# A change to a kernel

A Trainium2 kernel in raw Bass. Each change is traced through the code before it is run; then its result is given, and at the end why.

## The inputs

From the reference program:

~~~python
D_MODEL = 1024
BATCH = 1
SEQ = 128
DEPTH = 1
DEC_BATCH = 1
DEC_SEQ = 512
PAST_LEN = 256
GRID_W = 64
D_ATTN = D_MODEL // 2
HEAD_DIM = 64
N_HEADS_A = D_ATTN // HEAD_DIM
WIN_ROWS = 8
WIN_COLS = 16
D_POOL = D_MODEL // 4
POOL_WINDOWS = (2, 4, 8, 16)
POOL_GROUP_DIM = D_POOL // len(POOL_WINDOWS)
D_CONV = D_MODEL // 4
CONV_WIDTH = 31
D_MIX = D_ATTN + D_POOL + D_CONV
D_IN = 3 * D_ATTN + D_POOL + 2 * D_CONV
N_EXPERTS = 16
N_GROUPS = 4
EXPERTS_PER_GROUP = N_EXPERTS // N_GROUPS
TOP_K = 2
D_FF = 512
EPS = 1e-6
kernel_name = "hybrid_natten_pool_conformer_moe_diffusion_step"
_drawn_inputs = setup_inputs
def setup_inputs(seed: int = 0) -> dict:
    key = jax.random.key(seed)
    ks = jax.random.split(key, 32)
    def nrm(k, shape, s):
        return jax.random.normal(k, shape, jnp.float32) * s
    return {
        "x_prompt": nrm(ks[0], (BATCH, SEQ, D_MODEL), 1.0),
        "x_sample": nrm(ks[1], (DEC_BATCH, DEC_SEQ, D_MODEL), 1.0),
        "cache_k": nrm(ks[2], (DEC_BATCH, DEPTH, PAST_LEN, N_HEADS_A, HEAD_DIM), 1.0),
        "cache_v": nrm(ks[3], (DEC_BATCH, DEPTH, PAST_LEN, N_HEADS_A, HEAD_DIM), 1.0),
        "c": nrm(ks[4], (DEC_BATCH, D_MODEL), 1.0),
        "c_ctx": nrm(ks[5], (D_MODEL,), 1.0),
        "w_ada": nrm(ks[6], (DEPTH, D_MODEL, 6 * D_MODEL), 0.5 * D_MODEL ** -0.5),
        "b_ada": nrm(ks[7], (DEPTH, 6 * D_MODEL), 0.02),
        "norm1_g": 1.0 + nrm(ks[8], (DEPTH, D_MODEL), 0.1),
        "norm2_g": 1.0 + nrm(ks[9], (DEPTH, D_MODEL), 0.1),
        "w_in": nrm(ks[10], (DEPTH, D_MODEL, D_IN), D_MODEL ** -0.5),
        "w_out": nrm(ks[11], (DEPTH, D_MIX, D_MODEL), D_MIX ** -0.5),
        "rpb": nrm(ks[12], (DEPTH, N_HEADS_A, 2 * WIN_ROWS - 1, 2 * WIN_COLS - 1), 0.1),
        "pool_w": nrm(ks[13], (DEPTH, len(POOL_WINDOWS), POOL_GROUP_DIM, POOL_GROUP_DIM), POOL_GROUP_DIM ** -0.5),
        "pool_scale": 1.0 + nrm(ks[14], (DEPTH, D_POOL), 0.1),
        "conv_w": nrm(ks[15], (DEPTH, CONV_WIDTH, D_CONV), CONV_WIDTH ** -0.5),
        "conv_b": nrm(ks[16], (DEPTH, D_CONV), 0.02),
        "conv_ln_g": 1.0 + nrm(ks[17], (DEPTH, D_CONV), 0.1),
        "conv_ln_b": nrm(ks[18], (DEPTH, D_CONV), 0.02),
        "conv_pw_w": nrm(ks[19], (DEPTH, D_CONV, D_CONV), D_CONV ** -0.5),
        "conv_pw_b": nrm(ks[20], (DEPTH, D_CONV), 0.02),
        "w_router": nrm(ks[21], (D_MODEL, N_EXPERTS), D_MODEL ** -0.5),
        "b_router": nrm(ks[22], (N_EXPERTS,), 0.01),
        "moe_w_gate": nrm(ks[23], (DEPTH, N_EXPERTS, D_MODEL, D_FF), D_MODEL ** -0.5),
        "moe_w_up": nrm(ks[24], (DEPTH, N_EXPERTS, D_MODEL, D_FF), D_MODEL ** -0.5),
        "moe_w_down": nrm(ks[25], (DEPTH, N_EXPERTS, D_FF, D_MODEL), D_FF ** -0.5),
        "final_g": 1.0 + nrm(ks[26], (D_MODEL,), 0.1),
    }
def setup_inputs(seed=0):
    import zlib
    import numpy as np
    out = dict(_drawn_inputs(seed))
    spreads = {}
    factors = {'cache_k': 3.01,
     'rpb': 8.0,
     'pool_scale': 2.688,
     'conv_b': 6.061,
     'conv_ln_g': 2.879,
     'conv_ln_b': 6.258,
     'conv_pw_b': 8.0}
    for name, (base, spread) in spreads.items():
        noise = np.random.default_rng([zlib.crc32(name.encode()), seed]).standard_normal(out[name].shape)
        drawn = base * np.exp(spread * noise) if base else spread * noise
        out[name] = __import__('jax').numpy.asarray(drawn.astype(out[name].dtype))
    for name, factor in factors.items():
        out[name] = (out[name] * factor).astype(out[name].dtype)
    return out
~~~

## The kernel

This version passes the check below. Parts that the changes do not touch are left out, as marked.

~~~python
from contextlib import ExitStack
import numpy as np
import concourse.bass as bass
from concourse import mybir
from concourse.alu_op_type import AluOpType as ALU
ACT = mybir.ActivationFunctionType
F32 = mybir.dt.float32
U32 = mybir.dt.uint32
I32 = mybir.dt.int32
AX = mybir.AxisListType
P = 128
D = 1024
KD = D // P
NCTX = 128
NLAT = 512
NTOK = NLAT + NCTX
TT = NTOK // P
ROWS, COLS = 8, 64
G, GC = 8, 8
H, DH = 8, 64
DA = H * DH
PAST = 256
WR, WC = 8, 16
NE, NG, EPG = 16, 4, 4
DFF = 512
FC = DFF // P
TAPS = 31
HALO = TAPS // 2
EPS = 1e-6
NEG = -1e30
PADP = 8
LP = NLAT + 2 * PADP + NCTX + 2 * PADP
LC = NLAT + 2 * HALO + NCTX + 2 * HALO
CTXP = NLAT + 2 * PADP
CTXC = NLAT + 2 * HALO
NACC = LC - 2 * HALO
CAP = [P] * 6 + [96] * 6 + [64] * 4
EXTRA = 32
WIDE = 2
VISIT = [0, 1, 12, 2, 6, 7, 13, 3, 8, 9, 14, 4, 10, 11, 15, 5]
def most_overflow():
    left, n = 2 * NTOK, 0
    for least in sorted(c + 1 + EXTRA * (p == WIDE) for p, c in enumerate(CAP)) + [P] * (2 * NTOK // P):
        if left < least:
            return n
        left, n = left - least, n + 1
MAXOV = most_overflow()
MAXOV += MAXOV % 2
NT = NE + MAXOV + 2
# ... lines 50 to 56 stand in the diff
CO, _o = {}, 0
for _n, _w in CW:
    CO[_n] = (_o, _o + _w)
    _o += _w
CWID = _o
VR = [("c_ctx", 8), ("c", 8), ("norm1_g", 8), ("b_ada", 48)]
VR2 = [("norm2_g", 8), ("pool_scale", 2), ("conv_b", 2), ("conv_ln_g", 2), ("conv_ln_b", 2), ("conv_pw_b", 2)]
VO, _o = {}, 0
for _n, _w in VR:
    VO[_n] = (_o, _w)
    _o += _w
NVEC = _o
_o = 2 * TAPS
for _n, _w in VR2:
    VO[_n] = (_o, _w)
    _o += _w
NCW = _o
def shape_constants():
    c = np.zeros((P, CWID), np.float32)
    def put(name, v):
        c[:, CO[name][0]:CO[name][1]] = v
    p = np.arange(P)
    put("ident", np.eye(P))
    put("tri", p[:, None] < p[None, :])
    put("ones", 1.0)
    put("iota", p[None, :])
    put("tok", p[:, None] + P * np.arange(TT)[None, :])
    put("tie", (np.arange(4)[None, :] < np.arange(4)[:, None]).reshape(1, 16))
    e = np.ones((P, 2, 2, 8))
    w_of = np.array([[2, 4], [8, 16]])
    for ch in range(2):
        for half in range(2):
            w = w_of[ch, half]
            for i in range(8):
                e[64 * half:64 * half + 64, ch, 0, i] = w / min(w, i + w // 2)
                e[64 * half:64 * half + 64, ch, 1, i] = w / min(w, 8 - i + w // 2)
    put("edge", e.reshape(P, 32))
    put("invw", 1.0 / w_of.T[p // 64])
    put("cols2", 0.0)
    put("fold", p[:, None] % 32 == np.arange(16)[None, :])
    put("thr", P * np.arange(8)[None, :])
    gq, qc = p // 64, p % 64 // 8
    k = np.arange(256)
    gk, kc = k // 64, k % 64 // 8
    m = np.zeros((P, 3, 256))
    for v, t in enumerate((0, 1, 3)):
        qcol = (2 * t + gq) * 8 + qc
        kcol = (2 * t - 1 + gk) * 8 + kc
        cs = np.clip(qcol - WC // 2, 0, COLS - WC)
        ok = (kcol[None] >= cs[:, None]) & (kcol[None] < cs[:, None] + WC) & (kcol[None] >= 0) & (kcol[None] < COLS)
        m[:, v] = np.where(ok, 0.0, NEG)
    put("mask", m.reshape(P, 768))
    return c
def fill_plan(evacuation):
    plan = [(("vec",), "D")]
    turned = [(("xT", i, h), "AD"[h]) for i in range(TT) for h in range(2)]
    plan += turned[0:6] + [(("ada", 0), "A")] + turned[6:] + [(("adT", 0), "A"), (("ada", 2), "A"), (("adT", 2), "A")]
    plan += [(("cw",), "D")]
    for j in (1, 3):
        plan += [(("ada", j), "A"), (("adT", j), "A")]
    plan += [(("pa", m), "A") for m in range(4)] + [(("pac",), "A"), (("ada", 4), "A")]
    plan += [(("g", m), "A") for m in range(2)] + [(("gc",), "A"), (("adT", 4), "A"), (("ada", 5), "A")]
    plan += [(("q", m), "A") for m in range(4)] + [(("qc",), "A"), (("adT", 5), "A"), (("ada", 6), "A")]
    plan += [(("ck", i), "A") for i in range(2)]
    plan += [(("k", m), "A") for m in range(4)] + [(("kc",), "A"), (("adT", 6), "A"), (("ada", 7), "A")]
    plan += [(("mu",), "D"), (("muc",), "D")]
    plan += [(("v", m), "A") for m in range(2)] + [(("var",), "D"), (("varc",), "D")]
    plan += [(("v", m), "A") for m in range(2, 4)] + [(("vc",), "A"), (("adT", 7), "A"), (("ada", 8), "A")]
    plan += [(("ko",), "A"), (("pl", 0), "A"), (("pl", 1), "A"), (("plc",), "A"), (("adT", 8), "A")]
    for j in range(STEPS):
        scores = [(("S", 2 * j + u), "A") for u in range(2) if j < PAIRS]
        turned = [(("PT", 2 * j - 2 + u), "A") for u in range(2) if 1 <= j < PAIRS + 1]
        others = [(key, "D" if key[0] in ("Sc", "wo") else "A") for key in BESIDE.get(j, ())]
        plan += turned + scores + others if evacuation or j >= PAIRS else scores + turned + others
        if j >= 5 and j % 4 == 1:
            plan.append((("R", j // 4 - 1), "D"))
    plan += [(("PTc", 0), "A"), (("PTc", 1), "A"), (("wo", 0, 1), "D"), (("wo", 1, 0), "D"), (("aT", 4), "A")]
    for i in range(1, TT + LAG):
        if 1 < i < TT:
            plan.append((("wo", i, 0), "D"))
# ... lines 137 to 174 left out
def build(nc, t):
# ... lines 176 to 180 left out
    bank = [ctx.enter_context(nc.psum_tensor(f"bank{i}", [P, 512], F32)) for i in range(8)]
# ... lines 182 to 188 left out
    vecT = sb("vecT", [P, NVEC])
    cwT = sb("cwT", [P, NCW])
    cond = sb("cond", [P, KD, 32])
    adr = sb("adr", [P, P])
    mod = sb("mod", [P, 6, 2, KD])
    poolw = sb("poolw", [P, 2, P])
    pww = sb("pww", [P, 2, 256])
    wrb = sb("wrb", [P, (KD + 1) * NE])
    st = sb("st", [P, 3, 32])
    ss = sb("ss", [P, 3, TT])
    ridx = sb("ridx", [P, NT], U32)
    gi = sb("gi", [P, 2], U32)
    slot_u = sb("slot_u", [P, 2, TT], U32)
    wts = sb("wts", [P, 2, TT])
    oi = sb("oi", [P, 36], I32)
    wr = wrb[:, 0:KD * NE].rearrange("p (k n) -> p k n", k=KD)
    br = wrb[:, KD * NE:]
    def K(name):
        return cst[:, CO[name][0]:CO[name][1]]
    def V(name):
        return (vecT if name in dict(VR) else cwT)[:, VO[name][0]:VO[name][0] + VO[name][1]]
    ident = K("ident")
    hT = ra[:, :].rearrange("p (k n) -> p k n", k=KD)
    bc = ra[:, 0:4096].rearrange("p (b n) -> p b n", b=4)
    cuts, o = [], 0
    for n in (4 * NTOK, 4 * 640, 4 * PAST, 4 * NCTX, 4 * 520, 520, 2 * 520, 512, H * 256, 1024, 2048, 1024):
        cuts.append(rb[:, o:o + n])
        o += n
    assert o <= 16984
    qT, kT, kcT, kpT = (v.rearrange("p (m n) -> p m n", m=4) for v in cuts[0:4])
    vl = cuts[4].rearrange("p (j h e) -> p j h e", j=4, h=H)
    vp = cuts[5].rearrange("p (h e) -> p h e", h=H)
    vc = cuts[6].rearrange("p (j h e) -> p j h e", j=2, h=H)
    at = cuts[7]
    raw = cuts[8].rearrange("p (h r w) -> p h r w", h=H, r=8)
    bm = cuts[9].rearrange("p (b n) -> p b n", b=4)
    pr = cuts[10].rearrange("p (b n) -> p b n", b=4)
    pts = cuts[11].rearrange("p (b n) -> p b n", b=2)
    hT0 = cuts[9].rearrange("p (k n) -> p k n", k=KD)
    ckr = cuts[10][:, 0:1024].rearrange("p (j n) -> p j n", j=2)
    odd = rb[:, 0:12288].rearrange("p (q n) -> p q n", q=3)
    bc2 = rb[:, 12288:14336].rearrange("p (b n) -> p b n", b=2)
    h2 = rb[:, 14336:16384].rearrange("p (b n) -> p b n", b=2)
    rowhot = rb[:, 12288:12288 + 10 * P].rearrange("p (b n) -> p b n", b=10)
    tilehot = rb[:, 13568:13568 + 10 * NT].rearrange("p (b n) -> p b n", b=10)
    firsthot = rb[:, 14100:14110].rearrange("p (a e) -> p a e", e=2)
    before = rb[:, 13568 + 10 * NT:13568 + 10 * NT + (TT + 1) * NE]
    up, s1, s2 = (rc[:, i * 2 * LP:(i + 1) * 2 * LP].rearrange("p (m n) -> p m n", m=2) for i in range(3))
    mT = rc[:, :].rearrange("p (k n) -> p k n", k=KD)
    xn = re[:, 0:2048].rearrange("p (b n) -> p b n", b=2)
    junk = re[:, 2048:3072]
    junk2 = ra[:, 4096:5120]
    e0, e1, e2, e3 = 2 * LC, 2 * LC + 2 * NTOK, 2 * LC + 2 * NTOK + 2 * NACC, 2 * LC + 4 * NTOK + 2 * NACC
    yc = re[:, 0:e0].rearrange("p (m n) -> p m n", m=2)
    sg = re[:, e0:e1].rearrange("p (m n) -> p m n", m=2)
    acc = re[:, e1:e2].rearrange("p (m n) -> p m n", m=2)
    df = re[:, e2:e3].rearrange("p (m n) -> p m n", m=2)
    rs = re[:, 0:NTOK]
    mrow = re[0:48, 5312:5440]
    vrow, cwrow, rprow = re[:, 5000:5128], re[:, 5128:5256], re[:, 5256:5304]
    h2T = re[:, 0:5120].rearrange("p (k n) -> p k n", k=KD)
    xg = rc[:, 0:2048].rearrange("p (b n) -> p b n", b=2)
    xt = rc[:, 2048:4096].rearrange("p (b k n) -> p b k n", b=2, k=KD)
    hid = rc[:, 4096:5120].rearrange("p (b n) -> p b n", b=2)
    yo = re[:, 0:2048].rearrange("p (b n) -> p b n", b=2)
    gs = re[:, 2048:3072].rearrange("p (b n) -> p b n", b=2)
    hidT = re[:, 3072:4096].rearrange("p (b n) -> p b n", b=2)
    wset = [[slots[:, s, :] for s in EVEN], [odd[:, q, :] for q in range(3)]]
    fy = slots[:, :, :].rearrange("p a b -> p (a b)")[:, 0:2 * TT * D].rearrange("p (c k n) -> p c k n", c=TT, k=2)
    xg2 = ra[0:EXTRA, 3072:4096]
    xt2 = ra[:, 4096:4352].rearrange("p (k n) -> p k n", k=KD)
    gs2, hid2, hidT2, yo2 = ra[:, 4352:4480], ra[:, 4480:4608], ra[:, 4608:4736], ra[:, 4736:4992]
    diag = rb[:, 14336:14336 + 2 * TT * P].rearrange("p (k c n) -> p k c n", k=2, c=TT)
    picked = rb[:, 15616:15616 + NTOK]
    ylast = ra[:, 3072:4096]
    pa_, pb_ = ra[:, 4096:4416], ra[:, 4416:4736]
    rw = re[:, 5120:5440]
    S = {n: sem(n) for n in """cst_in rest_in w3_in vec_in cw_in small_in poolw_in cachek_in cachev_in rpb_in rpad_out rwin_out raw_in bc_in bc2_in
        psum_full evac_a evac_d cond_zero cond_ready ssq_ready ms_ready sqrt_ready xn_ready mod_ready h_ready h0_ready
        pads_ready rpad_ready ones_ready tap_done df_ready sq_ready sd_ready yn_ready
# ... lines 269 to 275 stand in the diff
    w_odd = [sem(f"w_odd{i}") for i in range(3)]
    x_in = [sem(f"x_in{i}") for i in range(TT)]
    h2_out = [sem(f"h2_out{i}") for i in range(2)]
    xg_in = [sem(f"xg_in{i}") for i in range(2)]
    y_out = [sem(f"y_out{i}") for i in range(2)]
    fy_in = [sem(f"fy_in{i}") for i in range(TT)]
    def chained(eng, name):
        n = [0]
        def link(ins):
            n[0] += 1
            ins.then_inc(S[name], 1)
            eng.wait_ge(S[name], n[0])
        return link
    def filled(eng, *key):
        eng.wait_ge(S["psum_full"], NTH[key] + 1)
        return bank[BANK[key]]
    def emptied(eng, *key):
        eng.wait_ge(S["evac_a" if WHO[key] == "A" else "evac_d"], TURN[key])
    def group(ap):
        return ap.rearrange("p (r g c) -> p g c r", r=ROWS, g=G)
    def ungroup(ap):
        return ap.rearrange("p (g c r) -> p g c r", r=ROWS, g=G)
    def by_columns(ap, i):
        return ap.rearrange("p k (s r) -> p k r s", r=ROWS)[:, :, 2 * i:2 * i + 2]
    def by_rows(ap, i):
        return ap.rearrange("p m (r i c) -> p i m c r", r=ROWS, i=TT - 1)[:, i]
    def ge(eng, s, n):
        if not (isinstance(n, int) and n <= 0):
            eng.wait_ge(S[s] if isinstance(s, str) else s, n)
    def over_tiles(eng, body, over_body=None):
        for n in range(NE):
            if n == NE - 1:
                eng.wait_ge(S["oi_ready"], 1)
                more = eng.value_load(oi[0:1, 0:1], min_val=0, max_val=MAXOV)
            body(n // 2, n % 2)
        with eng.If(more > 0):
            (over_body or body)(NE // 2, 0)
            with eng.If(more > 1):
                (over_body or body)(NE // 2, 1)
            with eng.If(more > 2):
                with eng.Fori(NE // 2 + 1, NE // 2 + MAXOV // 2) as i:
                    for b in range(2):
                        with eng.If(more > i * 2 + (b - NE)):
                            (over_body or body)(i, b)
                    eng.nop()
    def turn(i, b):
        return 2 * i + b if isinstance(i, int) else NE
    def place(n):
        return VISIT[n] if n < NE else n
    def cap(n):
        return CAP[VISIT[n]] if n < NE else P
    def pieces(n):
        return 0 if n == NE - 1 else {P: 1, 96: 6, 64: 2}[cap(n)]
    def stored(b, n):
        return 16 * sum(pieces(m) for m in range(b, min(n, NE), 2))
    def y_stored(i, b):
        if isinstance(i, int):
            return stored(b, 2 * i + b) + 16 * max(0, i - NE // 2)
        return i * 16 + (stored(b, NE) - 16 * (NE // 2))
    block = ctx.enter_context(nc.Block())
    @block.sync
    def _(sp):
        sp.dma_start(cst[:, 0:P], t["consts"][:, 0:P]).then_inc(S["cst_in"], 16)
        for n, (key, _) in enumerate(LOADS):
            for i in range(TT) if n == 0 else ():
                if i < 4:
                    sp.dma_start(x[:, i, :], t["x_sample"][0, i * P:(i + 1) * P]).then_inc(x_in[i], 16)
                else:
                    sp.dma_start(x[:, 4, :], t["x_prompt"][0]).then_inc(x_in[4], 16)
            if n == 3:
                sp.dma_start(cst[:, P:], t["consts"][:, P:]).then_inc(S["rest_in"], 16)
            if n == 6:
                sp.dma_start(pww[:, :, :], t["conv_pw_w"][0].rearrange("(k p) n -> p k n", p=P)).then_inc(S["small_in"], 16)
                sp.dma_start(wr, t["w_router"].rearrange("(k p) n -> p k n", p=P)).then_inc(S["small_in"], 16)
                sp.dma_start(br, t["b_router"].rearrange("(a n) -> a n", a=1).to_broadcast([P, NE])).then_inc(S["small_in"], 16)
            if n == 7:
                sp.dma_start(ckr[:, :, :], t["cache_k"][0, 0].rearrange("(j p) h e -> p j (h e)", p=P)).then_inc(S["cachek_in"], 16)
                for j in range(2):
                    sp.dma_start(vc[:, j, :, 0:DH], t["cache_v"][0, 0, j * P:(j + 1) * P]).then_inc(S["cachev_in"], 16)
            if BEFORE[n] is not None:
# ... lines 356 to 400 left out
        def store(b, tile):
            sp.wait_ge(S["y_evac_a"], tile + 1)
            sp.wait_ge(S["y_evac_d"], tile + 1)
# ... lines 404 to 465 left out
        for c in range(TT):
            sp.wait_ge(S["out_ready"], c + 1)
            if c < 4:
                sp.dma_start(t["y_sample"][0, c * P:(c + 1) * P], fy[:, c, 1, :]).then_inc(S["out_done"], 16)
            else:
                sp.dma_start(t["y_prompt"][0], fy[:, c, 1, :]).then_inc(S["out_done"], 16)
        sp.wait_ge(S["out_done"], 16 * TT)
    @block.scalar
    def _(act):
        link = chained(act, "act_chain")
# ... lines 476 to 646 left out
        def h2_out_of_psum(i):
            for hf in range(2):
                b = filled(act, "hT", i, hf)
                evac(h2T[:, 4 * hf:4 * hf + 4, i * P:(i + 1) * P], b[:, :].rearrange("p (k n) -> p k n", k=4))
# ... lines 651 to 677 left out
        def tiles(i, b):
# ... lines 679 to 693 left out
            if turn(i, b) == 1:
                act.wait_ge(S["sel_full"], 1)
                sc.activation(picked[:, 0:512], bank[4][:, :], ACT.Copy).then_inc(S["sel_evac_a"], 1)
# ... lines 697 to 703 left out
            if turn(i, b) == NE - 1:
                sc.activation(ylast[:, 0:512], bank[4][:, :], ACT.Copy).then_inc(S["y_evac_a"], 1)
                act.wait_ge(S["y_full"], 2 * NE)
                sc.activation(ylast[:, 512:D], bank[5][:, :], ACT.Copy).then_inc(S["y_evac_d"], 1)
            else:
                sc.activation(yo[:, b, 0:w], bank[4][:, 0:w], ACT.Copy).then_inc(S["y_evac_a"], 1)
# ... lines 710 to 717 left out
        for d in range(TT):
            act.wait_ge(S["x2_ready"], d + 1)
            sc.activation(fy[:, d, 1, :], x[:, d, :], ACT.Square, accum_out=ss[:, 0, d:d + 1]).then_inc(S["ssq3_ready"], 1)
            act.wait_ge(S["ms3_ready"], d + 1)
            sc.activation(ss[:, 1, d:d + 1], ss[:, 0, d:d + 1], ACT.Sqrt).then_inc(S["sqrt3_ready"], 1)
    @block.vector
    def _(dve):
        link = chained(dve, "dve_chain")
# ... lines 726 to 811 left out
            emptied(dve, "S", 8 * tile + 7)
# ... lines 813 to 836 left out
        def add_mixed(i, hf):
            if (i, hf) == (0, 0):
                dve.wait_ge(S["bc_in"], 16 * 4)
            b = filled(dve, "wo", i, hf)
            cols = slice(512 * hf, 512 * hf + 512)
            link(v.tensor_tensor(b[:, :], b[:, :], bc[:, 0 if i < 4 else 1, cols], ALU.mult))
            v.tensor_tensor(x[:, i, cols], x[:, i, cols], b[:, :], ALU.add).then_inc(S["evac_d"], 1)
# ... lines 844 to 859 left out
        for i in range(TT):
# ... lines 861 to 877 left out
            ins = v.scalar_tensor_tensor(h2[:, i % 2, :], x[:, i, :], ss[:, 2, i:i + 1],
                                         bc[:, 2, :] if i < 4 else bc2[:, 0, :], ALU.mult, ALU.mult)
# ... lines 880 to 1024 left out
        link(v.tensor_tensor(tv, jj, row16(off), ALU.is_ge))
        link(v.tensor_tensor(tu, jj, row16(upto), ALU.is_lt))
        link(v.tensor_tensor(tv, tv, tu, ALU.mult))
        link(v.tensor_tensor(tv, tv, row16(K("iota")[:, 0:NE]), ALU.mult))
        link(v.tensor_reduce(names[:, 1:1 + MAXOV], tv, AX.X, ALU.add))
        link(v.tensor_tensor(pairs, K("iota")[:, 2:NE].unsqueeze(2).to_broadcast([P, 14, 14]),
                             base[:, 2:NE].unsqueeze(1).to_broadcast([P, 14, 14]), ALU.is_equal))
        link(v.tensor_tensor(pairs, pairs, K("iota")[:, 2:NE].unsqueeze(1).to_broadcast([P, 14, 14]), ALU.mult))
        link(v.tensor_reduce(names[:, 1 + MAXOV:], pairs, AX.X, ALU.add))
        v.tensor_copy(oi[:, 0:1 + MAXOV + 14], names).then_inc(S["oi_ready"], 1)
        pf = ra[:, 4096:4160].rearrange("p (b n) -> p b n", b=2)
        for k in range(2):
            link(v.tensor_tensor(tmp, aff, hot[:, k], ALU.mult))
            link(v.tensor_reduce(wts[:, k, :], three(tmp), AX.X, ALU.add))
        link(v.tensor_tensor(pf[:, 1, 0:TT], wts[:, 0, :], wts[:, 1, :], ALU.add))
        link(v.reciprocal(pf[:, 1, 8:8 + TT], pf[:, 1, 0:TT]))
        for k in range(2):
            link(v.tensor_tensor(wts[:, k, :], wts[:, k, :], pf[:, 1, 8:8 + TT], ALU.mult))
        for b in range(2):
            dve.wait_ge(h2_out[b], 16 * (3 - b))
        v.tensor_tensor(diag, ident.unsqueeze(1).unsqueeze(1).to_broadcast([P, 2, TT, P]),
                        wts[:, :, :].unsqueeze(3).to_broadcast([P, 2, TT, P]), ALU.mult).then_inc(S["diag_ready"], 1)
        b = filled(dve, "table")
        evac(ridx[:, 2:NT], b[:, 2:NT])
        def xt_out(i, b):
            c = cap(turn(i, b))
            dve.wait_ge(S["xt_full"], i * 4 + (2 * b + 2))
            ge(dve, "gu_full", i * 4 + (2 * b - 2))
            v.tensor_copy(xt[:, b, 4:8, 0:c],
                          bank[1][:, :].rearrange("p (k n) -> p k n", k=4)[:, :, 0:c]).then_inc(S["xt_evac_d"], 1)
        def selection():
            mine = ov
            link(v.tensor_scalar(mine, til, float(VISIT[-1]), None, ALU.is_equal))
            link(v.tensor_tensor(mine, mine, wts[:, :, :], ALU.mult))
            hots = rowhot.rearrange("p (k i) n -> p k i n", k=2)
            link(v.tensor_tensor(hots, hots, mine.unsqueeze(3).to_broadcast([P, 2, TT, P]), ALU.mult))
            v.tensor_tensor(hots[:, 0], hots[:, 0], hots[:, 1], ALU.add).then_inc(S["sel_ready"], 1)
        def tiles(i, b):
            c = cap(turn(i, b))
            dve.wait_ge(S["silu_done"], i * 2 + (b + 1))
            dve.wait_ge(S["gu_full"], i * 4 + (2 * b + 2))
            ge(dve, "hidT_full", i * 4 + (2 * b - 2))
            for cols in {P: (slice(0, 256), slice(256, 512)), 96: (slice(0, 256), slice(256, 384)),
                         64: (slice(0, 128), slice(128, 256))}[c]:
                v.tensor_tensor(hid[:, b, cols], gs[:, b, cols], bank[3][:, cols], ALU.mult).then_inc(S["hid_done"], 1)
            if turn(i, b) == WTILE:
                dve.wait_ge(S["more_silu"], 1)
                v.tensor_tensor(hid2, gs2, bank[1][:, 0:P], ALU.mult).then_inc(S["more_hid"], 1)
            if turn(i, b) == 1:
                dve.wait_ge(S["sel_full"], 1)
                v.tensor_copy(picked[:, 512:NTOK], bank[5][:, 0:P]).then_inc(S["sel_evac_d"], 1)
            dve.wait_ge(S["hidT_full"], i * 4 + (2 * b + 2))
            ge(dve, "y_full", i * 4 + (2 * b - 2))
            a, w = {P: (256, 256), 96: (256, 128), 64: (128, 128)}[c]
            v.tensor_copy(hidT[:, b, a:a + w], bank[7][:, 0:w]).then_inc(S["hidT_evac_d"], 1)
            if turn(i, b) == WTILE:
                v.tensor_copy(hidT2, bank[7][:, 256:384]).then_inc(S["more_hidT_evac"], 1)
            xt_out(i + b, 1 - b)
            if turn(i, b) == 0:
                selection()
            if turn(i, b) == NE - 1:
                return
            dve.wait_ge(S["y_full"], i * 4 + (2 * b + 2))
            ge(dve, y_out[b], y_stored(i, b))
            a, w = (256, 256) if c == 64 else (512, 256 if c == 96 else 512)
            v.tensor_copy(yo[:, b, a:a + w], bank[5][:, 0:w]).then_inc(S["y_evac_d"], 1)
        over_tiles(dve, tiles)
        def mean_square(c):
            dve.wait_ge(S["ssq3_ready"], c + 1)
            v.tensor_scalar(ss[:, 0, c:c + 1], ss[:, 0, c:c + 1], 1.0 / D, EPS, ALU.mult, ALU.add).then_inc(S["ms3_ready"], 1)
        def inverse(c):
            dve.wait_ge(S["sqrt3_ready"], c + 1)
            v.reciprocal(ss[:, 2, c:c + 1], ss[:, 1, c:c + 1]).then_inc(S["rms3_ready"], 1)
        def finished(c):
            dve.wait_ge(S["rms3_ready"], c + 1)
            v.scalar_tensor_tensor(fy[:, c, 1, :], x[:, c, :], ss[:, 2, c:c + 1], bc[:, 2, :],
                                   ALU.mult, ALU.mult).then_inc(S["out_ready"], 1)
        dve.wait_ge(S["bcend_in"], 16 * 3)
        for c in range(FIRST):
            dve.wait_ge(fy_in[c], 32)
# ... lines 1105 to 1117 stand in the diff
            if c >= 1:
                inverse(c - 1)
                finished(c - 1)
        mean_square(TT - 1)
        inverse(TT - 1)
        finished(TT - 1)
    @block.gpsimd
    def _(pool):
        link = chained(pool, "pool_chain")
        g = nc.gpsimd
        g.memset(cond[:, :, :], 0.0).then_inc(S["cond_zero"], 1)
        link(g.memset(rprow[0:120, :], 0.0))
        pool.dma_start(rprow[0:120, 0:31], t["rpb"][0].rearrange("h a b -> (h a) b")).then_inc(S["rpb_in"], 16)
        pool.dma_start(cwrow[0:2 * TAPS, :], t["conv_w"][0].rearrange("k (m p) -> (k m) p", p=P)).then_inc(S["cw_in"], 16)
        for name, rows in VR2:
            src = t[name]
            if len(src.shape) == 2:
                src = src[0]
            o = VO[name][0]
            pool.dma_start(cwrow[o:o + rows, :], src.rearrange("(a p) -> a p", p=P)).then_inc(S["cw_in"], 16)
        g.memset(poolw[:, :, :], 0.0).then_inc(S["rpad_ready"], 1)
        g.memset(vp[:, :, DH:DH + 1], 1.0).then_inc(S["ones_ready"], 1)
        g.memset(rc[:, 0:2 * LP], 0.0).then_inc(S["pads_ready"], 1)
        g.memset(cuts[11], 0.0).then_inc(S["zeros_ready"], 1)
        pool.wait_ge(S["rpad_ready"], 1)
        for q in range(4):
            a, m = 64 * (q % 2), q // 2
            pool.dma_start(poolw[a:a + 64, m, a:a + 64], t["pool_w"][0, q]).then_inc(S["poolw_in"], 16)
        pool.wait_ge(S["rpb_in"], 16)
        pool.dma_start(t["rpad"], rprow[0:120, :]).then_inc(S["rpad_out"], 16)
        filled(pool, "xT", TT - 1, 1)
        g.memset(re[:, 0:e0], 0.0).then_inc(S["pads_ready"], 1)
        def modulation(vec, a=0, n=KD):
            emptied(pool, "adT", 2 * vec + (a + n) // 4 - 1)
            m = mod[:, vec, :, a:a + n]
            def both(rows):
                return rows.unsqueeze(1).to_broadcast([P, 2, n])
            ins = g.tensor_tensor(m, m, both(V("b_ada")[:, 8 * vec + a:8 * vec + a + n]), ALU.add)
            if vec in (1, 4):
                link(ins)
                link(g.tensor_scalar(m, m, 1.0, None, ALU.add))
                ins = g.tensor_tensor(m, m, both(V("norm1_g" if vec == 1 else "norm2_g")[:, a:a + n]), ALU.mult)
            ins.then_inc(S["mod_ready"], 1)
        pool.wait_ge(S["evac_d"], 1)
        for a in (0, 4):
            modulation(0, a, 4)
            modulation(1, a, 4)
        pool.wait_ge(S["h_ready"], KD)
        g.tensor_copy(hT0[:, :, 0:64], hT[:, :, NLAT - 64:NLAT])
        g.tensor_copy(hT0[:, :, 64:128], hT[:, :, 0:64]).then_inc(S["h0_ready"], 1)
        pool.wait_ge(S["rpad_out"], 16)
        rp = t["rpad"].rearrange("(h a) w -> h a w", h=H)
        flat = t["rwin"].rearrange("q h a w -> (q h a w)")
        pool.wait_ge(S["zeros_ready"], 1)
        pool.dma_start(flat[0:8].unsqueeze(0), cuts[11][0:1, 0:8]).then_inc(S["rwin_out"], 16)
        pool.dma_start(flat[8 + 16384:24576].rearrange("(a b) -> a b", a=8), cuts[11][0:8, 0:1023]).then_inc(S["rwin_out"], 16)
        for qr in range(ROWS):
            pool.dma_start(flat[8 + 2048 * qr:8 + 2048 * qr + 2048].rearrange("(h a w) -> h a w", h=H, a=8),
                           rp[:, 7 - qr:15 - qr, 0:32]).then_inc(S["rwin_out"], 16)
        pool.wait_ge(S["rwin_out"], 16 * (ROWS + 2))
        for gq in range(2):
            for qc in range(GC):
                a = 15 - 8 * gq - qc
                pool.dma_start(cuts[8][64 * gq + 8 * qc:64 * gq + 8 * qc + 8, :],
                               flat[a:a + 16384].rearrange("(q n) -> q n", q=ROWS)).then_inc(S["raw_in"], 16)
        emptied(pool, "pac")
        seg = ((PADP, 0, NLAT), (CTXP + PADP, NLAT, NCTX))
        def mean(src, m, half):
            p = slice(64 * half, 64 * half + 64)
            for a, b, w in seg:
                link(g.tensor_scalar(df[p, m, b:b + w], src[p, m, a:a + w], K("invw")[p, m:m + 1], None, ALU.mult))
        pool.wait_ge(S["rest_in"], 16)
        link(g.tensor_tensor(s1[:, :, 1:LP], up[:, :, 0:LP - 1], up[:, :, 1:LP], ALU.add))
        mean(s1, 0, 0)
        link(g.tensor_tensor(s2[:, :, 2:LP - 1], s1[:, :, 1:LP - 2], s1[:, :, 3:LP], ALU.add))
        mean(s2, 0, 1)
        link(g.tensor_tensor(s1[:, :, 4:LP - 3], s2[:, :, 2:LP - 5], s2[:, :, 6:LP - 1], ALU.add))
        mean(s1, 1, 0)
        link(g.tensor_tensor(s2[:, :, 8:LP - 7], s1[:, :, 4:LP - 11], s1[:, :, 12:LP - 3], ALU.add))
        mean(s2, 1, 1)
# ... lines 1198 to 1227 left out
        for q, (vec, who) in enumerate(((0, 1), (0, 0), (2, 1), (1, 1))):
            pool.dma_start(bc[:, q, :], row(vec, who)).then_inc(S["bc_in"], 16)
# ... lines 1230 to 1232 left out
        for i in range(TT):
            if i < TT - 1:
                pool.wait_ge(S["hn_ready"], i + 1)
                g.tensor_tensor(h2[:, i % 2, :], h2[:, i % 2, :], bc[:, 3, :], ALU.add).then_inc(S["h2_ready"], 1)
# ... lines 1237 to 1240 left out
        def gate_rows():
# ... lines 1242 to 1244 left out
            for q, src in enumerate((row(3, 1), row(3, 0), t["final_g"].rearrange("(a n) -> a n", a=1).to_broadcast([P, D]))):
                pool.dma_start(bc[:, q, :], src).then_inc(S["bcend_in"], 16)
# ... lines 1247 to 1279 left out
        for c in range(TT):
            for k in range(2):
                g.indirect_dma_start(fy[:, c, k, :], None, t["yd"],
# ... lines 1283 to 1285 left out
    def _(pe):
# ... lines 1287 to 1318 left out
        def keep_warm(n):
            for _ in range(n):
                mm(bank[7][:, 0:P], ident, ident, start=True, stop=True)
# ... lines 1322 to 1325 left out
        for i in range(TT):
            pe.wait_ge(S["xn_ready"], i + 1)
            for hf in range(2):
                transposes(("xT", i, hf), [xn[:, i % 2, (4 * hf + q) * P:(4 * hf + q + 1) * P] for q in range(4)])
# ... lines 1330 to 1355 left out
        keep_warm(10)
# ... lines 1357 to 1445 left out
        def project_out(i, hf):
            if not wo:
                wo.extend(slot("out", j).rearrange("p (k n) -> p k n", k=4) for j in range(2))
            b = take("wo", i, hf)
            for k in (4, 5, 6, 7, 0, 1, 2, 3):
                if (i, hf, k) == (0, 0, 0):
                    pe.wait_ge(S["mixed_ready"], 4)
                if (i, hf, k) == (4, 0, 0):
                    emptied(pe, "aT", 4)
                ins = mm(b[:, :], mT[:, k, i * P:(i + 1) * P], wo[k // 4][:, k % 4, 512 * hf:512 * hf + 512],
# ... lines 1456 to 1535 left out
        for i in range(1, TT + LAG):
# ... lines 1537 to 1539 left out
            if c >= 0:
# ... lines 1541 to 1544 left out
                for hf in range(2):
                    transposes(("hT", c, hf), [h2[:, c % 2, (4 * hf + q) * P:(4 * hf + q + 1) * P] for q in range(4)])
            if i < TT:
                project_out(i, 1)
            if i >= TT:
                keep_warm(6)
# ... lines 1551 to 1554 left out
        for j in (10, 11):
            ada(j)
            keep_warm(2)
# ... lines 1558 to 1566 left out
        keep_warm(4)
# ... lines 1568 to 1574 left out
        keep_warm(12)
# ... lines 1576 to 1584 left out
        def xT(i, b, hf):
            if hf == 0:
# ... lines 1587 to 1590 left out
            for q in range(4):
                ins = nc.tensor.transpose(bank[hf][:, q * P:q * P + c], xg[0:c, b, 4 * hf + q:D:KD], ident[0:c, 0:c])
# ... lines 1593 to 1615 left out
        def down_rows(hf, wd, ht, lead):
            for f in range(FC):
                if lead and f == 2:
                    lead()
                ins = mm(bank[4 + hf][:, :], ht[:, f * P:(f + 1) * P], wd[:, f, 512 * hf:512 * hf + 512],
                         start=f == 0, stop=f == FC - 1)
            return ins
        def down_halves(to, wd, ht, a, w):
            for n, f in enumerate((0, 2, 1, 3)):
                for h in range(2):
                    o = f % 2 * P + f // 2 * 64
                    ins = mm(to[64 * h:64 * h + 64, 0:w], ht[:, o:o + 64], wd[:, f, 512 * h + a:512 * h + a + w],
                             start=n == 0, stop=n == FC - 1)
            return ins
        def down_quarters(to, wd, ht):
            for f in range(FC):
                for h in range(4):
                    ins = mm(to[32 * h:32 * h + 32, 0:256], ht[:, 256 + 32 * f:288 + 32 * f], wd[:, f, 256 * h:256 * h + 256],
# ... lines 1634 to 1647 left out
        def tiles(i, b):
# ... lines 1649 to 1657 left out
                    ins = nc.tensor.transpose(bank[0][:, EXTRA * q:EXTRA * q + EXTRA], xg2[:, q:D:KD],
                                              ident[0:EXTRA, 0:EXTRA])
                ins.then_inc(S["more_xt"], 1)
            ge(pe, "hid_done", i * 4 + 2 * b)
            if c == P:
                ins = gate_up_rows(0, w, rows)
                if wide:
                    pe.wait_ge(S["more_xt_evac"], 1)
                    ins = gate_up_more(0, w)
                ins.then_inc(S["gu_full"], 1)
                w = weights(i, b, 1)
                ins = gate_up_rows(1, w, rows)
                if wide:
                    ins = gate_up_more(1, w)
                ins.then_inc(S["gu_full"], 1)
            elif c == 96:
                gate_up_halves(0, w, rows)
                gate_up_quarters(0, w, rows).then_inc(S["gu_full"], 1)
                w = weights(i, b, 1)
                gate_up_quarters(1, w, rows)
                gate_up_halves(1, w, rows).then_inc(S["gu_full"], 1)
            else:
                gate_up_halves(0, w, rows).then_inc(S["gu_full"], 1)
                w = weights(i, b, 1)
                gate_up_halves(1, w, rows).then_inc(S["gu_full"], 1)
            if turn(i, b) == 0:
                table()
                b_ = take("gateT")
                pe.wait_ge(S["mod_ready"], 8)
                give(nc.tensor.transpose(b_[0:16, 0:P], mod[:, 5, :, :].rearrange("p s k -> p (s k)"), ident))
            if wide:
                pe.wait_ge(S["more_silu"], 1)
            xT(i + b, 1 - b, 0)
            if turn(i, b) == 1:
                pe.wait_ge(S["sel_ready"], 1)
                pe.wait_ge(S["y_evac_a"], 1)
                pe.wait_ge(S["y_evac_d"], 1)
                for q in range(4):
                    nc.tensor.transpose(bank[4][:, q * P:(q + 1) * P], rowhot[:, q, :], ident)
                nc.tensor.transpose(bank[5][:, 0:P], rowhot[:, 4, :], ident).then_inc(S["sel_full"], 1)
            if turn(i, b) == WTILE + 1:
                pe.wait_ge(S["more_y_evac"], 1)
            ge(pe, "hidT_evac_a", i * 2 + b)
            ge(pe, "hidT_evac_d", i * 2 + b)
            for hf in range(2):
                pe.wait_ge(S["hid_done"], i * 4 + (2 * b + hf + 1))
                for n, f in enumerate({P: ((0, 1), (2, 3)), 96: ((0, 1), (2,)), 64: ((0,), (1,))}[c][hf]):
                    ins = nc.tensor.transpose(bank[6 + hf][:, n * P:(n + 1) * P], hid[:, b, f * P:(f + 1) * P], ident)
                if wide and hf == 1:
                    pe.wait_ge(S["more_hid"], 1)
                    ins = nc.tensor.transpose(bank[7][:, 256:384], hid2, ident)
                ins.then_inc(S["hidT_full"], 1)
            xT(i + b, 1 - b, 1)
            wd = weights(i, b, 2)
            if turn(i, b) == 0:
                emptied(pe, "table")
                emptied(pe, "gateT")
            if turn(i, b) == 1:
                pe.wait_ge(S["sel_evac_a"], 1)
                pe.wait_ge(S["sel_evac_d"], 1)
            ht = hidT[:, b, :]
            ge(pe, "y_evac_a", i * 2 + b)
            ge(pe, "y_evac_d", i * 2 + b)
            pe.wait_ge(S["hidT_evac_a"], i * 2 + (b + 1))
            if c == P:
                down_rows(0, wd, ht, lambda: pe.wait_ge(S["hidT_evac_d"], i * 2 + (b + 1))).then_inc(S["y_full"], 1)
                if wide:
                    pe.wait_ge(S["more_hidT_evac"], 1)
                    down_more(wd).then_inc(S["more_y"], 1)
                down_rows(1, wd, ht, None).then_inc(S["y_full"], 1)
            elif c == 96:
                down_halves(bank[4], wd, ht, 0, 512).then_inc(S["y_full"], 1)
                pe.wait_ge(S["hidT_evac_d"], i * 2 + (b + 1))
                down_quarters(bank[5], wd, ht).then_inc(S["y_full"], 1)
            else:
                pe.wait_ge(S["hidT_evac_d"], i * 2 + (b + 1))
                down_halves(bank[4], wd, ht, 0, 256).then_inc(S["y_full"], 1)
                down_halves(bank[5], wd, ht, 256, 256).then_inc(S["y_full"], 1)
        for hf in range(2):
            xT(0, 0, hf)
# ... lines 1738 to 1754 stand in the diff
                    pe.wait_ge(S["y_evac_d" if hf else "y_evac_a"], NE)
                mm(to[:, :], picked[:, c * P:(c + 1) * P], ylast[:, cols], start=c < FIRST, stop=True).then_inc(S["sum_ready"], 1)
    ctx.close()
_INS = ["x_prompt", "x_sample", "cache_k", "cache_v", "c", "c_ctx", "w_ada", "b_ada", "norm1_g", "norm2_g", "w_in",
        "w_out", "rpb", "pool_w", "pool_scale", "conv_w", "conv_b", "conv_ln_g", "conv_ln_b", "conv_pw_w",
        "conv_pw_b", "w_router", "b_router", "moe_w_gate", "moe_w_up", "moe_w_down", "final_g"]
_OUTS = [("y_prompt", (1, NCTX, D)), ("y_sample", (1, NLAT, D)), ("new_k", (1, 1, NCTX, H, DH)),
         ("new_v", (1, 1, NCTX, H, DH))]
_SCRATCH = [("h2d", (NTOK, D)), ("yd", (BIG * P, D)), ("modr", (64, P)), ("rpad", (120, 48)), ("rwin", (8, H, 8, 48))]
def kernel(**inputs):
    import numpy as _np
    import concourse.bacc as _bacc
    from concourse.bass_utils import run_bass_kernel_spmd as _run
    nc = _bacc.Bacc("TRN2", target_bir_lowering=False, num_devices=1)
    arrays, t = {}, {}
    for name in _INS + ["consts"]:
        a = shape_constants() if name == "consts" else _np.ascontiguousarray(inputs[name])
        arrays[f"in_{name}"] = a
        t[name] = nc.dram_tensor(f"in_{name}", a.shape, F32, kind="ExternalInput").ap()
    for name, shape in _OUTS:
        t[name] = nc.dram_tensor(f"out_{name}", shape, F32, kind="ExternalOutput").ap()
    for name, shape in _SCRATCH:
        t[name] = nc.dram_tensor(f"scratch_{name}", shape, F32, kind="Internal").ap()
    build(nc, t)
    r = _run(nc, [arrays], core_ids=[0])
    return tuple(r.results[0][f"out_{name}"] for name, _ in _OUTS)
~~~

## The check

Each version is built for the chip and then run in the instruction-level simulator with its race detector on. The run must end, and the outputs must be finite and agree with the reference within bounds. A version can fail by a data race, a semaphore race, a deadlock, NaN or inf, wrong values, a read of memory that it has not written, or a refusal by the build. The simulator fills memory that was never written with NaN and refuses most reads of bytes that still belong to an earlier tile.

## Change 1, to the kernel above

~~~diff
--- before.py
+++ after.py
@@ -50,7 +50,7 @@
 MORE = NE + MAXOV
 BIG = MORE + 1
 WTILE = VISIT.index(WIDE)
-FIRST = 2
+FIRST = 0
 RING = 6
 CW = [("ident", P), ("tri", P), ("ones", P), ("iota", P), ("tok", TT), ("tie", 16),
       ("edge", 32), ("invw", 2), ("cols2", 2), ("mask", 3 * 256), ("thr", 8), ("fold", 16)]
@@ -269,7 +269,7 @@
         act_ready bm_ready smax_done pv_done spread_ready mixed_ready o_free expc_done mrow_out kcache_out vcache_out
         ssq2_ready ms2_ready sqrt2_ready hn_ready h2_ready h2_last tiles_hot rows_hot route_ready ridx_ready oi_ready
         xt_full xt_evac_a xt_evac_d gu_full silu_done hid_done hidT_full hidT_evac_a hidT_evac_d y_full y_evac_a y_evac_d bcend_in
-        ahead_ready sel_ready sel_full sel_evac_a sel_evac_d diag_ready sum_ready x2_ready ssq3_ready ms3_ready sqrt3_ready rms3_ready out_ready out_done
+        sel_ready sel_full sel_evac_a sel_evac_d diag_ready sum_ready x2_ready ssq3_ready ms3_ready sqrt3_ready rms3_ready out_ready out_done
         more_in more_xt more_xt_evac more_silu more_hid more_hidT_evac more_y more_y_evac more_out
         zeros_ready zeros_out moe_stored over_stored gi_seen xg_seen gi_ready dve_chain pool_chain act_chain""".split()}
     w_slot = [sem(f"w_slot{i}") for i in range(3)]
@@ -1105,13 +1105,12 @@
             link(v.tensor_scalar(fy[:, c, 1, :], fy[:, c, 1, :], wts[:, 1, c:c + 1], None, ALU.mult))
             link(v.scalar_tensor_tensor(fy[:, c, 0, :], fy[:, c, 0, :], wts[:, 0, c:c + 1], fy[:, c, 1, :], ALU.mult, ALU.add))
             link(v.tensor_tensor(fy[:, c, 0, :], fy[:, c, 0, :], bc[:, 0, :], ALU.mult))
-            v.tensor_tensor(x[:, c, :], x[:, c, :], fy[:, c, 0, :], ALU.add).then_inc(S["ahead_ready"], 1)
-            dve.wait_ge(S["ahead_ready"], c + 1)
+            link(v.tensor_tensor(x[:, c, :], x[:, c, :], fy[:, c, 0, :], ALU.add))
         for c in range(TT):
             for hf in range(2):
                 dve.wait_ge(S["sum_ready"], 2 * c + hf + 1)
                 cols = slice(512 * hf, 512 * hf + 512)
-                link(v.tensor_tensor(fy[:, c, 0, cols], bank[(2, 6, 0, 4)[c % 4] + hf][:, :], bc[:, 0 if c < 4 else 1, cols], ALU.mult))
+                link(v.tensor_tensor(fy[:, c, 0, cols], bank[(2, 6, 4, 2)[c % 4] + hf][:, :], bc[:, 0 if c < 4 else 1, cols], ALU.mult))
             if c >= 1:
                 mean_square(c - 1)
             v.tensor_tensor(x[:, c, :], x[:, c, :], fy[:, c, 0, :], ALU.add).then_inc(S["x2_ready"], 1)
@@ -1738,17 +1737,17 @@
         keep_warm(4)
         over_tiles(pe, tiles)
         pe.wait_ge(S["diag_ready"], 1)
-        keep_warm(4)
         for c in range(TT):
             if c >= FIRST:
                 pe.wait_ge(fy_in[c], 32)
+            if c >= 3:
+                pe.wait_ge(S["x2_ready"], (1, 1)[c - 3])
             if c == 2:
-                pe.wait_ge(S["ahead_ready"], 1)
-            if c >= 4:
-                pe.wait_ge(S["x2_ready"], c - 3)
+                pe.wait_ge(S["y_evac_a"], NE)
+                pe.wait_ge(S["y_evac_d"], NE)
             for hf in range(2):
                 cols = slice(512 * hf, 512 * hf + 512)
-                to = bank[(2, 6, 0, 4)[c % 4] + hf]
+                to = bank[(2, 6, 4, 2)[c % 4] + hf]
                 for q in range(2) if c >= FIRST else ():
                     mm(to[:, :], diag[:, q, c, :], fy[:, c, q, cols], start=q == 0, stop=False)
                 if c == 0:
~~~

### Trace

1. The diff, hunk by hunk.
 - `FIRST = 2` becomes `FIRST = 0`. It touches `for c in range(FIRST)` on the vector queue and, on the tensor queue, `c >= FIRST`, the range of q and `start=c < FIRST`.
 - The semaphore list drops `ahead_ready`.
 - The vector prologue body ends in `link(...)` instead of `.then_inc(S["ahead_ready"], 1)` and its wait.
 - The vector read bank table goes from (2, 6, 0, 4) to (2, 6, 4, 2), still indexed by `c % 4`.
 - The tensor tail drops `keep_warm(4)` and replaces the waits at c = 2 and c >= 4 by `x2_ready` waits at c = 3 and 4 and `y_evac_a`/`y_evac_d` waits at c = 2. It also takes the new bank table.

2. `FIRST = 0` by hand. `for c in range(FIRST)` runs no trips, so the elementwise weighting of tiles 0 and 1 is gone. On the tensor queue, c = 0..4 all pass `c >= FIRST`, wait `fy_in[c]` at 32, and issue q = 0 with start=True and q = 1 with start=False. The `picked` matmul then has `start=c < FIRST`, which is False, and stop=True. Each bank is opened by one start matmul over 512 columns and 128 partitions and then accumulated. The sum is wts0·fy0 + wts1·fy1 + picked·ylast, then multiplied by the gate in `bc[:, 0 or 1]`. The earlier route for tiles 0 and 1 gave the same sum in two parts. Values agree.

3. Is `diag` filled for c = 0 and 1? It is written whole by one instruction, `[P, 2, TT, P]`, with `diag_ready`, and the tensor queue has `pe.wait_ge(S["diag_ready"], 1)` before the loop. It spans rb 14336 to 15616, and `picked` starts at 15616. No overlap.

4. Does the vector queue still know that `fy[:, c]` has landed for c = 0, 1 without its `fy_in` wait? It writes `fy[:, c, 0, cols]` only after `sum_ready` reaches 2c+hf+1. That increment sits on the last matmul, issued after `fy_in[c]` was waited for and after the q matmuls that read the same columns. The Trainium skill's TensorE page says matmuls complete in program order, so the reads of those columns are over. hf = 1 reads the other 512 columns. ScalarE writes `fy[:, d, 1, :]` after `x2_ready` at d+1, which follows both halves. Ordered.

5. `ahead_ready` has no user left in the printed lines: the increment, the vector wait and the tensor wait at c = 2 all go. That c = 2 wait had guarded banks 0 and 1 no more than `x`; those banks now leave the tail entirely. Dropping the `keep_warm(4)` writes to bank 7 removes a write and no wait.

6. c = 0 now writes bank 2 with diag matmuls before `y_evac_a` is waited for. Who last read banks 2 and 3? The gate and up banks: `hid` reads `bank[3]` after `silu_done`, and ScalarE's gate read of bank 2 comes before that count. The last `tiles` call waits for `hid_done` before the hidT transposes, so those reads have finished. For c = 1, banks 6 and 7 were read by the hidT evacuations, waited for by `hidT_evac_a` and `hidT_evac_d` before the down matmuls. Both pairs are free.

7. c = 2 takes banks 4 and 5. Their last static readers are the two `ylast` copies of turn NE-1 = 15, which raise `y_evac_a` and `y_evac_d` to 16 = NE. The added waits are for exactly NE. Could an overflow tile, later than turn 15, still be read? Its copies take the counts past NE, so NE alone does not cover them. Its rows must be stored before the gather that feeds `fy_in`; the lines that set the gather's waits are left out, and this point is left open without a finding. Nothing else in the tail uses 4 and 5.

8. Now the table over the five trips, both queues using `(2, 6, 4, 2)[c % 4] + hf`.
 - c = 0: index 0, banks 2, 3.
 - c = 1: index 1, banks 6, 7.
 - c = 2: index 2, banks 4, 5.
 - c = 3: index 3, banks 2, 3.
 - c = 4: index 4 % 4 = 0, banks 2, 3.
 Tiles 3 and 4 share a pair, back to back.

9. c = 3: `pe.wait_ge(S["x2_ready"], (1, 1)[0])` waits for 1. `x2_ready` reaches 1 on the add into x for c = 0, after both linked multiplies of banks 2 and 3 had completed. So tile 0's reads are over before tile 3 writes. Closed by that wait.

10. c = 4: the wait is `(1, 1)[1]` = 1 again, already met at c = 3. The other wait is `fy_in[4]` at 32, raised by gathers. Does anything order tile 4's start matmul on bank 2 after the vector read of bank 2 for tile 3? That read follows `sum_ready >= 7`, and bank 3's follows `sum_ready >= 8`; its own increment is in `dve_chain`, and `x2_ready` at 4 marks the tile. The tensor queue waits for neither. The wait lines inside `if c == 0` are skipped at c = 4. `fy_in[4]` comes from the Pool gathers into `fy`; the printed loop shows no wait on `x2_ready` or `dve_chain`, and lines 1283 to 1285 are left out.

11. Followed to the machine: after the last matmul of tile 3 the tensor queue goes straight on to tile 4. Its first matmul, `diag[:, 0, 4, :]` with start=True, writes all 128 partitions and 512 columns of bank 2. The vector engine may be as far back as tile 1 or 2, since only x2_ready >= 1 is known. So tensor write and vector read of the same bank and quadrants are unordered, for bank 2 and then for bank 3. The Trainium skill's PSUM page says that hardware does not arbitrate such a pair and that it must be guarded by bank and quadrant. If tile 4 wins, tile 3 also takes tile 4's sums, so wrong values would be the second consequence.

12. Remaining check for a hang: c = 3 and c = 4 need only x2_ready = 1, which needs only `sum_ready` 1 and 2 and the gate rows. No cycle. `mean_square`, `inverse` and `finished` keep their counts.

13. Weighing: the missing order between tile 3's reads and tile 4's writes of banks 2 and 3 holds on every schedule, whichever side happens to run first, so a race detector should meet it. Wrong values would come only on some timings. The forecast is a data race on PSUM banks 2 and 3; the remaining doubt is an unseen wait on the gather queue.

Verdict before the run: it fails with a data race (chance of passing: 4 in 100).

### Result

The version failed with a data race.

~~~text
PsumBankConflict: PSUM bank conflict (core 0): DVE READ(bank2) and the earlier PE WRITE(bank2) both use PSUM bank 2, partitions 0-31, and nothing orders them: the earlier instruction is PE instruction #2697 and engine DVE is only synchronized with PE instructions through #2691.
Prior Instruction I-6776 :  PE Matmult out=[dt.float32@bank2_set:[[512, 128], [1, 512]]] in=[dt.float32@ra_set+3072:[[5120, 128], [1, 512]], dt.float32@rb_set+16128:[[16984, 128], [1, 128]]] start_tensor_calc=False stop_tensor_calc=True tile_size=(128, 128) tile_position=(0, 0)  update:S[sum_ready]++1
Current Instruction I-2631 : DVE TensorTensor wait:S[sum_ready]>=7 out=[dt.float32@slots_set+6144:[[12288, 128], [1, 512]]] in=[dt.float32@bank2_set:[[512, 128], [1, 512]], dt.float32@ra_set:[[5120, 128], [1, 512]]] op=AluOpType.mult  update:S[dve_chain]++1
~~~

## Trying a fix

Steps 10 and 11 found this: PE #2697, reading `picked` at rb 16128, is tile 4's write of `bank2`; the DVE read at `sum_ready` 7 is tile 3's, and PE is not held. Tile 4 needs `x2_ready` 4, which covers both halves without another bank pair.

~~~diff
--- before.py
+++ after.py
@@ -1742,5 +1742,5 @@
                 pe.wait_ge(fy_in[c], 32)
             if c >= 3:
-                pe.wait_ge(S["x2_ready"], (1, 1)[c - 3])
+                pe.wait_ge(S["x2_ready"], (1, 4)[c - 3])
             if c == 2:
                 pe.wait_ge(S["y_evac_a"], NE)
~~~

The fourth `x2_ready` increment follows tile 3's linked reads of banks 2 and 3, so tile 4 writes only afterwards. It needs `sum_ready` 8, already issued by tile 3, so no cycle arises, and the fifth increment needs tile 4's sums. The remaining risk is an overflow tile's order before banks 4 and 5 at c = 2, which rests on left-out store and gather waits. That risk looks small. Chance of passing: 93 in 100.

The patched version passed the check.

The run confirms that holding tile 4 for `x2_ready` 4 clears the check; neither the overflow order at c = 2 nor a chip (not run) is settled by it. The patch cures the fault. It gives up any overlap of tile 4's matmuls with tile 3's vector reads and its add into `x`. Another place to mend is the bank choice: banks 6 and 7 for tile 4 on both queues, with a wait for tile 1's reads.

## Why change 1 failed

A reused PSUM pair needs its next write ordered after its latest reader on another engine. Before the change, tile 4 followed tile 0 on banks 2 and 3, so `c - 3`, which was 1, sufficed; with tile 3 in between it does not. The Trainium skill's PSUM page says such overlap is not arbitrated, raises an error and spoils reads, so a run on a chip can end with that error and wrong values (not run).

The trace in hindsight. The forecast before the run was right. Step 8 put tiles 3 and 4 on one pair, and step 10 found the wait already met.

Step 12 is false in "c = 3 and c = 4 need only x2_ready = 1": both also wait for `fy_in[c]` at 32, as step 10 itself says for c = 4.

Step 6's ScalarE read of bank 2 and evacuation of bank 6 rest on left-out lines. Its "before the down matmuls" is not exact for `hidT_evac_d`: the last static tile has 128 rows, and there the wait is the `lead` of `down_rows`, met at f == 2; it still precedes the tail. Step 5's remark on what the old c = 2 wait guarded does not hold for bank 1: in turn 15 `xt_out` reads `bank[1]` on the vector queue ahead of the instruction that raised `ahead_ready`, so that wait covered the read. The loss does no harm here, because the tail no longer uses that bank. Step 10's doubt about a hidden order through the gathers is settled by "nothing orders them". Step 7's overflow question stays open: the patched version keeps the wait for `NE`, and its pass need not have run such tiles.

To carry over. When a change shortens a rotation of PSUM banks, list the bank of every trip and, for each reuse, check that the writer is ordered, by its own wait or through other waits, after the latest earlier reader of that bank, not merely after the first.
